# A change to a kernel

A Trainium2 kernel in raw Bass. Each change is traced through the code before it is run; then its result is given, and at the end why.

## The inputs

From the reference program:

~~~python
D_MODEL = 1024
BATCH = 1
SEQ = 512
DEPTH = 2
CHUNK = 64
Q_BLOCK = 128
MLA_HEADS = 8
MLA_NOPE = 64
MLA_ROPE = 32
MLA_V = 64
Q_LORA = 384
KV_LORA = 256
ROPE_THETA = 10000.0
FOX_HEADS = 8
FOX_HEAD_DIM = 64
CONV_CHANNELS = 512
CONV_WIDTH = 31
FFN_HIDDEN = -(-8 * D_MODEL // (3 * 256)) * 256
N_BRANCHES = 3
RMS_EPS = 1e-6
LN_EPS = 1e-5
IN_SIZES = (
    Q_LORA,
    KV_LORA,
    MLA_ROPE,
    FOX_HEADS * FOX_HEAD_DIM,
    FOX_HEADS * FOX_HEAD_DIM,
    FOX_HEADS * FOX_HEAD_DIM,
    FOX_HEADS,
    2 * CONV_CHANNELS,
    N_BRANCHES * D_MODEL,
)
IN_WIDTH = int(sum(IN_SIZES))
IN_SPLITS = [int(v) for v in np.cumsum(IN_SIZES)[:-1]]
kernel_name = "hybrid_mla_fox_conformer_gated"
~~~

The reference program's inputs, by name, type and shape:

~~~text
x: float32 [1, 512, 1024]
positions: int32 [1, 512]
norm_mix_g: float32 [2, 1024]
w_in: float32 [2, 1024, 6312]
b_gate: float32 [2, 3072]
q_norm_g: float32 [2, 384]
w_uq: float32 [2, 384, 768]
kv_norm_g: float32 [2, 256]
w_ukv: float32 [2, 256, 1024]
b_forget: float32 [2, 8]
dw_kernel: float32 [2, 31, 512]
dw_bias: float32 [2, 512]
conv_ln_g: float32 [2, 512]
conv_ln_b: float32 [2, 512]
w_bo_a: float32 [2, 512, 1024]
w_bo_b: float32 [2, 512, 1024]
w_bo_c: float32 [2, 512, 1024]
w_out: float32 [2, 1024, 1024]
norm_ffn_g: float32 [2, 1024]
w_ffn_gate: float32 [2, 1024, 2816]
w_ffn_up: float32 [2, 1024, 2816]
w_ffn_down: float32 [2, 2816, 1024]
final_norm_g: float32 [1024]
~~~

## The kernel

This version passes the check below. Parts that the changes do not touch are left out, as marked.

~~~python
from contextlib import ExitStack, contextmanager
import numpy as np
import concourse.bass as bass
from concourse import mybir
F32 = mybir.dt.float32
F32R = mybir.dt.float32r
BF16 = mybir.dt.bfloat16
I32 = mybir.dt.int32
ALU = mybir.AluOpType
ACT = mybir.ActivationFunctionType
AX_X = mybir.AxisListType.X
P = 128
DEPTH, D, T = 2, 1024, 512
DT = D // P
TT = T // P
Q_LORA, KV_LORA = 384, 256
NOPE, ROPE, VDIM, HEADS = 64, 32, 64, 8
PAIRS = HEADS // 2
CONV, TAPS = 512, 31
CT = CONV // P
FFN = 2816
FT = FFN // P
THETA = 10000.0
RMS_EPS, LN_EPS = 1e-6, 1e-5
MLA_SCALE = (NOPE + ROPE) ** -0.5
FOX_SCALE = NOPE ** -0.5
CHUNK_MASK = 64
MASKED = -1e30
C_Q = 0
C_KV = C_Q + Q_LORA
C_KR = C_KV + KV_LORA
C_QB = C_KR + ROPE
C_KB = C_QB + HEADS * NOPE
C_VB = C_KB + HEADS * NOPE
C_F = C_VB + HEADS * NOPE
C_CONV = C_F + HEADS
C_GATE = C_CONV + 2 * CONV
IN_WIDTH = C_GATE + 3 * D
PARAMS = (("norm_mix_g", 8), ("norm_ffn_g", 8), ("b_gate", 24), ("q_norm_g", 3), ("kv_norm_g", 2), ("dw_bias", 4),
          ("conv_ln_g", 4), ("conv_ln_b", 4))
R_MIX, R_FFN, R_BG, R_Q, R_KV, R_DWB, R_LNG, R_LNB = (sum(n for _, n in PARAMS[:i]) for i in range(8))
ROWS = sum(n for _, n in PARAMS)
G_ROWS = [DEPTH * sum(n for _, n in PARAMS[:i]) + (DT if i else 0) for i in range(8)]
PARAM_ROWS = DEPTH * ROWS + DT
MISC = 2 * ROPE + HEADS
CONV_CH, LAT_CH, UP_CH, QKV_CH, MERGE_CH, OUT_CH, FFN_CH, DOWN_CH = 8, 8, 8, 12, 48, 8, 44, 24
CHUNKS = CONV_CH + LAT_CH + UP_CH + QKV_CH + MERGE_CH + OUT_CH + FFN_CH + DOWN_CH
TILES = 8 + 6 + 14 + 12 + 48 + 8 + 44 + 8
EVENTS = 8 + 8 + 15 + 12 + 48 + 8 + 44 + 24
EVACS = TILES - 8
BANKS = 4
SCORE_BANKS = 3
STEPS = 2 * HEADS * TT
RAW, SPLIT = 4, 2
DOWN_K = (8, 8, 6)
RAW_CREDIT, EVAC_CREDIT, EXP_CREDIT, TURN_CREDIT, O_CREDIT, STD_CREDIT = RAW, BANKS, SCORE_BANKS, 2, 1, 1
CONV_TAPS = (0, 0, 1, 1, 2, 2, 3, 3)
UP_TAPS = (1, 1, 0, 0, 0, 0, 1, 1)
LN_TURNS = 3
PASS2_TURNS = D // P // 2
SWISH = ((), (0, 1, 2), (3,), ())
OC_LOW = ((), (0, 1), (2,), (3,))
FEED = ("v0", "q0", "k0", "v1", "q1", "k1", "v2", "q2", "k2", "v3", "q3", "k3", "g0", "g1", "g2", "g3", "g4", "g5")
FEED_STEPS = (4, 3, 3, 4, 3, 4, 3, 4, 3, 3, 4, 3, 4, 3, 4, 3, 4, 3)
FEED_END = [sum(FEED_STEPS[:n + 1]) - 1 for n in range(len(FEED))]
FEED_UNITS = [u for n in FEED_STEPS for u in {3: (3, 3, 2), 4: (2, 2, 2, 2)}[n]] + [3, 3]
GATES_AHEAD = 3
V_TURN_STEPS = {12: 0, 20: 1, 28: 2, 36: 3}
PASS1 = [(3, c) for c in range(4)] + [(j, c) for j in range(GATES_AHEAD) for c in (2, 3)] + [(j, c) for j in range(4, 8) for c in range(4)]
PASS1_TAPS = [3, 3, 2, 2] + [1] * 6 + [3, 3, 2, 2]
STEP_TAPS = [1 + (g % 3 == 1) if g < 62 else 0 for g in range(64)]
TAP_LIST = [(0, k) for k in range(sum(CONV_TAPS) + sum(UP_TAPS))]
# ... lines 73 to 75 left out
P_AT = (0, P, 3 * P, 6 * P)
FOX_ORDER = ((0, 0, 0), (1, 0, P), (0, 3, 2 * P), (1, 3, 6 * P), (0, 1, 0), (1, 1, 2 * P), (0, 2, 4 * P), (1, 2, 7 * P))
CUM_ROWS = 32 + HEADS
P_T_STEP = 3 * P
P_T_SIZE = 3 * P_T_STEP + T
CHUNK_LIST = (
# ... lines 82 to 92 left out
RING_COUNTS = [16 * sum(c[3] for c in CHUNK_LIST[i::RAW]) for i in range(RAW)]
SQUARES, FEEDS = 5 + CT + 2 * DT, 5 + CT + DT + DT + FT + DT
LAT_AT = {2: (0, 1), 3: (2,), 4: (3, 4)}
LAST = (len(PASS1) + 16 + 8 + FFN // P * 2 + 8) % BANKS
UP_TILES = (2, 2, 1, 1, 2, 2, 0, TT)
UP_EVENTS = (2, 2, 1, 1, 2, 2, 1, TT)
HALVES = [(i + ROPE // 2) % ROPE for i in range(ROPE)]
LAT, CONVS, UP, QKV, MERGE, MERGE2, OUT, FF, DOWN = 0, 8, 16, 24, 36, 68, 84, 92, 136
X_BLOCKS = 4
WARM = (8, 4)
X_TILES = DT // X_BLOCKS
X_COPIES = (4, 5, 3, 2, 6, 7)
X_EARLY = 2
OWN = 1 + 4 + 2 + STEPS + DT + 1 + FT
TWO_PI = 2 * np.pi
ROUND = 1.5 * 2.0 ** 23
PI_PARTS = (6.28125, 4058 / 2.0 ** 21, 3.0199160e-7)
PI_DOWN = 3.1415925
def split_views(kind, size, to, of):
    H = ROPE // 2
    if kind == "misc":
        a = of[:, 0:4 * (ROPE + HEADS)].rearrange("p (k c) -> p k c", k=4)
        b = to[:, 0:4 * MISC].rearrange("p (k c) -> p k c", k=4)
        return [(b[:, :, 0:ROPE], a[:, :, 0:ROPE]), (b[:, :, ROPE:ROPE + H], a[:, :, H:ROPE]),
                (b[:, :, ROPE + H:2 * ROPE], a[:, :, 0:H]), (b[:, :, 2 * ROPE:MISC], a[:, :, ROPE:ROPE + HEADS])]
    return [(to[:, 0:size], of[:, 0:size])]
def step_of(g):
    pair, s = g // 8, g % 8
    return (pair, s // 4, s % 4, P_AT[s % 4]) if pair < PAIRS else (pair, *FOX_ORDER[s])
def score_slot(g):
    return (g + 2) % SCORE_BANKS
def tile_of(t, j):
    return t[:, bass.ds(j, 1), :].rearrange("p a t -> p (a t)")
class Count:
    def __init__(self, start=0):
        self.n, self.dyn = start, 0
    def add(self, by=1):
        self.n += by
        return self.value
    @property
    def value(self):
        return self.dyn + self.n
@contextmanager
def repeat(eng, times, per):
    with eng.Fori(0, times) as i:
        old = [(c, c.n, c.dyn) for c, _ in per]
        for c, by in per:
            if by:
                c.dyn = c.dyn + i * by
        yield i
        for (c, by), (_, n, _) in zip(per, old):
            assert c.n - n == by, f"a turn adds {c.n - n}, not {by} ({[k for k, (q, _) in enumerate(per) if q is c]})"
        for (c, by), (_, n, dyn) in zip(per, old):
            c.n, c.dyn = n + by * times, dyn
def layers(per):
    for l in range(DEPTH):
        old = [c.n for c, _ in per]
        yield l
        for (c, by), n in zip(per, old):
            assert l == DEPTH - 1 or c.n - n == by, f"a layer adds {c.n - n}, not {by}"
def trunk(nc, dram, out):
    KB = 1024
    base = nc.sbuf_base + (-nc.sbuf_base) % 64
    free = [base]
    def at(name, off, shape, dt=F32):
        return nc.alloc_sbuf_tensor_at(name, shape, dt, offset=off)
    def sb(name, shape, dt=F32):
        size = int(np.prod(shape[1:])) * (2 if dt == BF16 else 4)
        t = at(name, free[0], shape, dt)
        free[0] += size + (-size) % 32
        assert free[0] <= nc.sbuf_usable_end, (name, free[0] - nc.sbuf_usable_end)
        return t
# ... lines 165 to 177 left out
    out_g = [at(f"out_g{i}", u_off + 2 * i * KB, [P, T]) for i in range(4)]
    c_off = free[0]
    c_acc = sb("c_acc", [P, CT, T])
    ones = sb("ones", [P, P])
    ident = sb("ident", [P, P])
    ident_b = sb("ident_b", [P, P], BF16)
    mask_b = sb("mask_b", [P, P], BF16)
    params = sb("params", [P, PARAM_ROWS])
    par = sb("par", [P, ROWS + DT])
    dwk = sb("dwk", [P, CT, DEPTH * TAPS])
    dwk_l = sb("dwk_l", [P, CT, TAPS])
    b_f = sb("b_f", [P, DEPTH])
    exp_sink = sb("exp_sink", [P, 1])
    b_l = sb("b_l", [P, 1])
    eps_t = sb("eps_t", [P, 3])
    neg_max = sb("neg_max", [P, 4])
    row_sum = sb("row_sum", [P, 4])
    row_inv = sb("row_inv", [P, 4])
    std_col = sb("std_col", [P, TT])
    rstd_col = sb("rstd_col", [P, TT])
    cum_x = sb("cum_x", [P, T], F32R)
    head_col = sb("head_col", [P, PAIRS])
    r0 = free[0]
    free[0] += 91 * KB
    assert free[0] <= nc.sbuf_usable_end, free[0] - nc.sbuf_usable_end
    q_t = at("q_t", r0, [P, HEADS, T])
    k_t = at("k_t", r0 + 16 * KB, [P, HEADS, T])
    v_n = at("v_n", r0 + 32 * KB, [P, TT, HEADS * VDIM])
    oa_hi = at("oa_hi", r0 + 40 * KB, [P, PAIRS, T], F32R)
    oa_lo = at("oa_lo", r0 + 48 * KB, [P, PAIRS, T], F32R)
    ob_hi = at("ob_hi", r0 + 56 * KB, [P, PAIRS, T], F32R)
    ob_lo = at("ob_lo", r0 + 64 * KB, [P, PAIRS, T], F32R)
    p_b = at("p_b", r0 + 72 * KB, [P, 10 * P])
    p_t = [at(f"p_t{e}", r0 + 77 * KB + 4 * e * P_T_SIZE, [P, TT * P_T_STEP + 3 * P]) for e in range(2)]
    o_raw = at("o_raw", tmp_off + 4 * KB, [P, T])
    c_hi = at("c_hi", r0 + 40 * KB, [P, 5, T], F32R)
    c_lo = at("c_lo", r0 + 50 * KB, [P, 5, T], F32R)
    rstd_q = at("rstd_q", r0 + 60 * KB, [P, T])
    rstd_kv = at("rstd_kv", r0 + 62 * KB, [P, T])
    lat_sq = [at(f"lat_sq{i}", r0 + (64 + 2 * i) * KB, [P, T]) for i in range(2)]
    lat_acc = at("lat_acc", r0 + 68 * KB, [P, T])
    lat_std = at("lat_std", r0 + 70 * KB, [P, T])
    kv_std = at("kv_std", c_off + 2 * KB, [P, T])
    c_raw = at("c_raw", r0 + 72 * KB, [P, 5, T])
    rope_t = at("rope_t", r0 + 72 * KB, [P, 4, T])
    misc_t = at("misc_t", r0 + 82 * KB, [P, T])
    f_sum = at("f_sum", r0 + 88 * KB, [P, T])
    head_of = at("head_of", tmp_off + 6 * KB, [P, PAIRS, P], F32R)
    key_a = at("key_a", r0 + 84 * KB, [P, T])
    key_b = at("key_b", r0 + 86 * KB, [P, T])
# ... lines 228 to 255 left out
    with ExitStack() as ctx:
        bank = [ctx.enter_context(nc.psum_tensor(f"bank{i}", [P, 512], F32)) for i in range(8)]
# ... lines 258 to 260 left out
        def sem(name):
            return ctx.enter_context(nc.semaphore(name))
# ... lines 263 to 267 left out
        evac_act = sem("evac_act")
        rope_put = sem("rope_put")
        rope_turned = sem("rope_turned")
        lat_ready = sem("lat_ready")
        pool_own = sem("pool_own")
# ... lines 273 to 287 left out
        cum_ready = sem("cum_ready")
        cum_zero = sem("cum_zero")
        cum_hi = sem("cum_hi")
        cum_put = sem("cum_put")
        kr_ready = sem("kr_ready")
        kr_put = sem("kr_put")
# ... lines 294 to 296 left out
        mask_put = sem("mask_put")
# ... lines 298 to 301 left out
        turn_done = sem("turn_done")
        turn_out = sem("turn_out")
# ... lines 304 to 340 left out
        def passed(eng):
            eng.sem_inc(wait_held, 1)
        block = ctx.enter_context(nc.Block())
        @block.sync
        def _(sp):
            n = [0]
            freed = Count()
            def load(*parts):
                slot = n[0] % RAW
                sp.wait_ge(lo_done, freed.add())
                passed(sp)
                for to, src in parts:
                    sp.dma_start(to(raw[slot]), src).then_inc(raw_ready[slot], 16)
                n[0] += 1
            def block_of(w, row, k_tiles, col):
                src = w[bass.ds(row, k_tiles * P), bass.ds(col, P)].rearrange("(k p) c -> p k c", p=P)
                load((lambda r: r[:, 0:k_tiles * P].rearrange("p (k c) -> p k c", k=k_tiles), src))
            w_in, w_out, w_gate, w_up, w_down = (dram[k] for k in ("w_in", "w_out", "w_ffn_gate", "w_ffn_up", "w_ffn_down"))
            w_bo = [dram[k] for k in ("w_bo_a", "w_bo_b", "w_bo_c")]
            def x_block(i):
                cols = slice(i * X_TILES * P, (i + 1) * X_TILES * P)
                sp.dma_start(x_rows[:, :, cols], dram["x"][:, cols].rearrange("(t p) c -> p t c", p=P)).then_inc(in_x[i], 16)
            for l in layers([(freed, CHUNKS)]):
# ... lines 364 to 371 left out
                if l == 0:
# ... lines 373 to 377 left out
                    sp.dma_start(dw_rows[0:DEPTH * TAPS, :], dram["dw_kernel"]).then_inc(in_dw, 16)
                    sp.dma_start(pos_i[:], dram["positions"].broadcast_to([P, T])).then_inc(in_pos, 16)
                    with nc.allow_non_contiguous_dma("16 biases"):
                        sp.dma_start(b_f[2 * ROPE:MISC, :], dram["b_forget"].rearrange("l h -> h l")).then_inc(in_bf, 16)
# ... lines 382 to 393 left out
                def heads_of(w, row, k_tiles, width, col, cols, b):
                    parts = []
                    for k in range(k_tiles):
                        src = w[bass.ds(row + k * P, P), 4 * b * width:(4 * b + 4) * width].rearrange("p (h c) -> p h c", c=width)
                        to = lambda r, k=k: r[:, 4 * cols * k:4 * cols * (k + 1)].rearrange("p (h c) -> p h c", h=4)
                        parts.append((to, src[:, :, col:col + cols]))
                    load(*parts)
# ... lines 401 to 409 left out
                for at_n, name in enumerate(FEED[:QKV_CH]):
                    block_of(w_in, row, DT, C_QB + "qkv".index(name[0]) * HEADS * NOPE + int(name[1]) * P)
                for g in range(2 * GATES_AHEAD):
                    block_of(w_in, row, DT, C_GATE + g % 2 * D + g // 2 * P)
# ... lines 414 to 437 left out
            sp.wait_ge(put_done, TT * 16)
        @block.gpsimd
        def _(pool):
            sq, zero, stat = Count(DT), Count(), Count()
            pv, evac, fed, ohi, ol = Count(), Count(EVAC_CREDIT), Count(DT), Count(O_CREDIT), Count(O_CREDIT)
            own, fz, rt = Count(), Count(), Count()
            def clear(acc):
                nc.gpsimd.memset(acc[:], 0.0).then_inc(acc_zero, 1)
                pool.wait_ge(acc_zero, zero.add())
            def add_square(acc, ring, i):
                pool.wait_ge(sq_ready, sq.add())
                nc.gpsimd.tensor_tensor(acc[:], acc[:], ring[i % 2][:], ALU.add).then_inc(sq_added, 1)
                pool.wait_ge(sq_added, sq.value)
            def pair_low(pair):
                hi_out, lo_out = (oa_hi, ob_hi)[pair // PAIRS], (oa_lo, ob_lo)[pair // PAIRS]
                pool.wait_ge(o_hi_done, ohi.add())
                nc.gpsimd.tensor_tensor(lo_out[:, pair % PAIRS, :], o_raw[:], hi_out[:, pair % PAIRS, :].bitcast(F32),
                                        ALU.subtract).then_inc(o_lo_done, 1)
                pool.wait_ge(o_lo_done, ol.add())
                passed(pool)
            for s, credit in ((lo_done, RAW_CREDIT), (evac_done, EVAC_CREDIT), (exp_done, EXP_CREDIT),
                              (turn_out, TURN_CREDIT), (o_hi_done, O_CREDIT), (o_lo_done, O_CREDIT), (std_ready, STD_CREDIT),
                              (sq_ready, DT), (sq_added, DT)):
                pool.sem_inc(s, credit)
            nc.gpsimd.memset(ones[:], 1.0).then_inc(zero_ok, 1)
            nc.gpsimd.memset(eps_t[:, 0:1], RMS_EPS).then_inc(zero_ok, 1)
            nc.gpsimd.memset(eps_t[:, 1:2], LN_EPS).then_inc(zero_ok, 1)
            nc.gpsimd.memset(eps_t[:, 2:3], RMS_EPS / MLA_SCALE ** 2).then_inc(zero_ok, 1)
            nc.gpsimd.memset(u_pad[:, :, 0:TAPS - 1], 0.0).then_inc(zero_ok, 1)
            for l in layers([(sq, SQUARES), (zero, 5), (stat, 6), (pv, HEADS),
                                      (evac, EVACS), (fed, FEEDS), (ohi, HEADS), (ol, HEADS), (own, 2), (fz, 1), (rt, 2)]):
                pool.wait_ge(stat_done, stat.add())
                passed(pool)
# ... lines 471 to 479 left out
                F = slice(2 * ROPE, MISC)
                pool.wait_ge(evac_done, evac.add(6))
                passed(pool)
                nc.gpsimd.tensor_scalar(key_a[F, :], misc_t[F, :], b_l[F, :], 0.0, ALU.add, ALU.min).then_inc(forget_m, 1)
                nc.gpsimd.tensor_scalar(misc_t[F, :], misc_t[F, :], b_l[F, :], None, ALU.add).then_inc(pool_own, 1)
                pool.wait_ge(forget_m, fz.add())
                passed(pool)
                nc.gpsimd.tensor_scalar(f_sum[F, :], key_a[F, :], 2.0, None, ALU.mult).then_inc(pool_own, 1)
                pool.wait_ge(pool_own, own.add(2))
                nc.gpsimd.tensor_tensor(f_sum[F, :], f_sum[F, :], misc_t[F, :], ALU.subtract).then_inc(forget_z, 1)
                pool.wait_ge(forget_z, fz.value)
                M = slice(NOPE + ROPE, NOPE + ROPE + TT)
                if l == 0:
                    pool.wait_ge(trig, 2)
                    pool.wait_ge(const_ok, 3)
                nc.gpsimd.memset(q_t[M, :, :], 0.0).then_inc(mask_zero, 1)
                nc.gpsimd.memset(k_t[M, :, :], 0.0).then_inc(mask_zero, 1)
                pool.wait_ge(mask_zero, 2 * (l + 1))
                half = ones[M, 0:CHUNK_MASK].unsqueeze(1).broadcast_to([TT, HEADS, CHUNK_MASK])
                for b in range(TT):
                    mine = ident[M, NOPE + ROPE + b:NOPE + ROPE + b + 1]
                    first, second = b * P, b * P + CHUNK_MASK
                    nc.gpsimd.tensor_scalar(q_t[M, :, first:first + CHUNK_MASK], half, mine, None, ALU.mult).then_inc(mask_put, 1)
                    nc.gpsimd.tensor_scalar(k_t[M, :, second:second + CHUNK_MASK], half, mine, MASKED, ALU.mult, ALU.mult).then_inc(mask_put, 1)
                pool.wait_ge(mask_put, 2 * TT * (l + 1))
                if l == 0:
                    nc.gpsimd.tensor_scalar(cum_x[:], ident[:].unsqueeze(1).broadcast_to([P, TT, P]), 0.0, None, ALU.mult).then_inc(cum_zero, 1)
                    pool.wait_ge(cum_zero, 1)
                    nc.gpsimd.memset(head_col[:], 0.0).then_inc(cum_zero, 1)
                    pool.wait_ge(cum_zero, 2)
                    for n in range(4):
                        first = 32 * n + n // 2
                        nc.gpsimd.tensor_copy(head_col[32 * n:32 * n + HEADS, :],
                                              ident[32 * n:32 * n + HEADS, first:first + HEADS:2]).then_inc(cum_zero, 1)
                        pool.wait_ge(cum_zero, 3 + n)
                pool.wait_ge(cum_ready, l + 1)
                passed(pool)
                for e in range(2):
                    nc.gpsimd.tensor_copy(cum_x[64 * e:64 * e + HEADS, :], f_sum[F, :]).then_inc(cum_hi, 1)
                    pool.wait_ge(cum_hi, 2 * l + 1 + e)
                nc.gpsimd.tensor_copy(head_of[:], head_col[:].unsqueeze(2).broadcast_to([P, PAIRS, P])).then_inc(cum_put, 1)
                pool.wait_ge(cum_put, 3 * l + 1)
                for e in range(2):
                    nc.gpsimd.tensor_tensor(cum_x[64 * e + 32:64 * e + CUM_ROWS, :], f_sum[F, :], cum_x[64:64 + HEADS, :].bitcast(F32),
                                            ALU.subtract).then_inc(cum_put, 1)
                    pool.wait_ge(cum_put, 3 * l + 2 + e)
                evac.add(CONV_CH + 2)
                for g in range(HEADS):
                    if g % 4 == 0:
                        pool.wait_ge(rope_turned, rt.add())
                    rows = slice(ROPE * (g % 4), ROPE * (g % 4 + 1))
                    nc.gpsimd.tensor_tensor(q_t[NOPE:NOPE + ROPE, g, :], rope_t[rows, g // 4 * 2, :],
                                            rope_t[rows, g // 4 * 2 + 1, :], ALU.add).then_inc(rope_put, 1)
                evac.add(12)
                for pair in range(2 * PAIRS):
                    if pair:
                        pair_low(pair - 1)
                pair_low(2 * PAIRS - 1)
                pool.wait_ge(pv_done, pv.add(HEADS))
                passed(pool)
                clear(ln_acc)
                for j in range(CT):
                    add_square(ln_acc, ln_sq, j)
                stat.add(2)
                pool.wait_ge(feed_lo, fed.add(5 + CT))
                passed(pool)
                clear(x_acc)
                for j in range(DT):
                    add_square(x_acc, x_sq, j)
                pool.wait_ge(stat_done, stat.add())
                passed(pool)
                clear(x_acc)
                for j in range(DT if l < DEPTH - 1 else DT - 1):
                    add_square(x_acc, x_sq, j)
                evac.add(EVACS - 20 - 8)
                fed.add(FEEDS - 5 - CT)
        @block.scalar
        def _(act):
            ev, evac, sqa, stat, own, lr = Count(), Count(EVAC_CREDIT), Count(DT), Count(), Count(), Count()
            mt, olo = Count(), Count(O_CREDIT)
            vt, mx, tn, pv, ohi, fl, kr, yr, fr, ce, co = (Count() for _ in range(11))
            rr = [Count() for _ in range(RAW)]
            def split(i):
                size, kind, _, dmas = CHUNK_LIST[i % CHUNKS]
                slot = i % RAW
                act.wait_ge(raw_ready[slot], rr[slot].add(16 * dmas))
                act.wait_ge(mm_done, ev.add(CHUNK_LIST[(i - 2) % CHUNKS][2]))
                last = None
                for to, of in split_views(kind, size, w_hi[i % SPLIT], raw[slot]):
                    last = nc.scalar.copy(to, of)
                last.then_inc(hi_done, 1)
            def feed(src, gain, hi, sq, i, first=False):
                nc.scalar.activation(hi, src, ACT.Copy, scale=gain).then_inc(feed_hi, 1)
                if not first:
                    act.wait_ge(sq_added, sqa.value - 1)
                    passed(act)
                sqa.add()
                nc.scalar.activation(sq[i % 2][:], src, ACT.Square).then_inc(sq_ready, 1)
            def root(std, size, eps, scale=1.0):
                act.wait_ge(stat_done, stat.add())
                nc.scalar.activation(std[:], stat_bank[:], ACT.Sqrt, scale=1.0 / (size * scale ** 2),
                                     bias=eps_t[:, eps:eps + 1]).then_inc(std_ready, 1)
            def row_squares(first, last):
                for t in range(first, last):
                    nc.scalar.activation(row_sq[:, t, :], x_rows[:, t, :], ACT.Square, accum_out=row_sum[:, t:t + 1]).then_inc(row_done, 1)
            def first_root():
                row_squares(2, TT)
                act.wait_ge(row_done, TT)
                nc.scalar.activation(std_col[:], row_sum[:], ACT.Sqrt, scale=1.0 / D, bias=eps_t[:, 0:1]).then_inc(col_std, 1)
            def first_rstd():
                act.wait_ge(stat_done, stat.add())
                nc.scalar.copy(rstd_x[:], stat_bank[:]).then_inc(std_ready, 1)
            def first_tables():
                act.wait_ge(par_turned, 2)
                nc.scalar.copy(params[:, DEPTH * DT:PARAM_ROWS], o_bank[:, DEPTH * DT:PARAM_ROWS])
                nc.scalar.copy(dwk[:], o_bank[:, P:P + CT * DEPTH * TAPS].rearrange("p (c k) -> p c k", c=CT)).then_inc(par_ok, 1)
            def angle_tables():
                act.wait_ge(angles, 2)
                nc.scalar.activation(cos_t[:], tmp[2][:], ACT.Sin).then_inc(trig, 1)
                nc.scalar.activation(sin_t[:], tmp[3][:], ACT.Sin, scale=const_sb[:, 3 * P + 1:3 * P + 2]).then_inc(trig, 1)
            def exp_table():
                nc.scalar.activation(exp_sink[:], eps_t[:, 0:1], ACT.Exp)
            def attention():
                def turn(g):
                    act.wait_ge(turn_done, tn.add())
                    if g % 8 == 0:
                        if g:
                            act.wait_ge(pv_done, pv.value)
                        pv.add()
                    _, e, q, _ = step_of(g)
                    to = p_t[e][:, q * P:q * P + (q + 1) * P_T_STEP].rearrange("p (k c) -> p k c", c=P_T_STEP)[:, :, 0:P]
                    nc.scalar.copy(to, t_bank[g % 2][:, 0:(q + 1) * P].rearrange("p (k q) -> p k q", q=P)).then_inc(turn_out, 1)
                def pair_out(pair):
                    hi_out = (oa_hi, ob_hi)[pair // PAIRS]
                    act.wait_ge(pv_done, ohi.add())
                    act.wait_ge(o_lo_done, olo.value)
                    olo.add()
                    nc.scalar.copy(o_raw[:], o_bank[:])
                    nc.scalar.copy(hi_out[:, pair % PAIRS, :], o_bank[:]).then_inc(o_hi_done, 1)
                for g in range(STEPS):
                    pair, s = g // 8, g % 8
# ... lines 621 to 652 left out
            def first_split(c):
                act.wait_ge(raw_ready[c], rr[c].add(16))
                nc.scalar.copy(w_hi[c][:], raw[c][:]).then_inc(hi_done, 1)
# ... lines 656 to 669 left out
            for l in layers([(ev, EVENTS), (evac, EVACS), (sqa, SQUARES), (stat, 6), (own, 1), (lr, 5), (mt, EVENTS), (olo, HEADS), (vt, PAIRS),
# ... lines 671 to 673 left out
                for c in range(LAT_CH):
# ... lines 675 to 685 left out
                    if c in (0, 1, 3, 4, 5):
                        act.wait_ge(evac_done, evac.add())
                        act.wait_ge(sq_added, sqa.value - 1)
                        sqa.add()
# ... lines 690 to 698 left out
                for c in range(CONV_CH):
                    split(CONVS + c + 2)
                    evac.add()
                    if c % 2 == 0:
                        act.wait_ge(evac_done, evac.value)
                        nc.scalar.activation(tmp[1][:], tmp[0][:], ACT.Sigmoid).then_inc(sig_done, 1)
                    if c == 1:
# ... lines 706 to 712 left out
                    if 3 <= c < 7:
                        if c == 3:
                            act.wait_ge(kr_ready, kr.add())
                        nc.scalar.copy(k_t[NOPE:NOPE + ROPE, 2 * c - 6:2 * c - 4, :],
                                       key_a[0:ROPE, :].unsqueeze(1).broadcast_to([ROPE, 2, T])).then_inc(kr_put, 1)
                mt.add(LAT_CH + CONV_CH)
                for c in range(UP_CH):
# ... lines 720 to 743 left out
                for m, (j, c) in enumerate(PASS1):
# ... lines 745 to 750 left out
                    if c < 2:
                        act.wait_ge(evac_done, evac.value)
                        nc.scalar.activation(gate[c][:], tmp[c][:], ACT.Sigmoid,
                                             bias=par[:, R_BG + c * DT + j:R_BG + c * DT + j + 1]).then_inc(sig_done, 1)
# ... lines 755 to 775 left out
                def pass2(i, turn=0):
                    for c in range(4):
                        split(MERGE2 + 4 * turn + c + 2)
                        evac.add()
                        e = c // 2
                        if c % 2 == 0:
                            act.wait_ge(evac_done, evac.value)
                            nc.scalar.activation(gate[e][:], tmp[e][:], ACT.Sigmoid,
                                                 bias=par[:, bass.ds(i * 2 + (R_BG + 2 * DT + e), 1)]).then_inc(sig_done, 1)
                        else:
                            act.wait_ge(y_ready, yr.add())
                            nc.scalar.copy(tile_of(y_hi, i * 2 + e), y_sum[e][:]).then_inc(feed_hi, 1)
# ... lines 788 to 790 left out
                with repeat(act, 2, [(ev, 4), (evac, 4), (sqa, 4), *((r, 16) for r in rr)]) as i:
                    for c in range(4):
                        split(OUT + c + 2)
                        act.wait_ge(evac_done, evac.add())
                        j = i * 4 + c
                        feed(tile_of(x_t, j), par[:, bass.ds(j + R_FFN, 1)], tile_of(h_hi, j), x_sq, c)
                def hidden(i, first=False):
                    for c in range(4):
                        split(FF + c + 2)
                        if first and c == 0:
                            root(x_std, D, 0)
                        evac.add()
                        if c % 2 == 0:
                            act.wait_ge(evac_done, evac.value)
                            nc.scalar.activation(tmp[1][:], tmp[0][:], ACT.Sigmoid).then_inc(sig_done, 1)
                        else:
                            act.wait_ge(ff_ready, fr.add())
                            nc.scalar.copy(tile_of(f_hi, i * 2 + c // 2), tmp[2][:]).then_inc(feed_hi, 1)
# ... lines 809 to 811 left out
                for i in range(2):
                    for c in range(12):
# ... lines 814 to 816 left out
                        if c % 3 == 2:
                            act.wait_ge(evac_done, evac.add())
                            j = i * 4 + c // 3
                            if not last:
# ... lines 821 to 837 left out
        def _(dve):
# ... lines 839 to 842 left out
            def mine(ins):
                ins.then_inc(dve_own, 1)
                dve.wait_ge(dve_own, own.add())
            def mine_later(ins):
                ins.then_inc(dve_own, 1)
                own.add()
            def mine_now():
                dve.wait_ge(dve_own, own.value)
            def split(i):
                size, kind = CHUNK_LIST[i % CHUNKS][:2]
                dve.wait_ge(hi_done, hi.add())
                h, last = w_hi[i % SPLIT], None
                for (to, of), (part, _) in zip(split_views(kind, size, w_lo[i % SPLIT], raw[i % RAW]),
                                               split_views(kind, size, h, raw[i % RAW])):
                    last = nc.vector.tensor_tensor(to, of, part.bitcast(F32), ALU.subtract)
                last.then_inc(lo_done, 1)
            tiles = [0]
            def tile_ready():
                dve.wait_ge(mm_done, mm.add())
                tiles[0] += 1
                return (tiles[0] - 1) % BANKS
            def evacuated(ins):
                ins.then_inc(evac_done, 1)
                out_n.add()
            def evacuated_here():
                dve.wait_ge(evac_done, out_n.value)
            def scaled(to, b, by, rows=slice(0, P), scale=None):
                if scale is None:
                    return nc.vector.tensor_tensor(to, s_bank[b][rows, :], by[rows, :], ALU.mult)
                return nc.vector.scalar_tensor_tensor(to, s_bank[b][rows, :], scale, by[rows, :], ALU.mult, ALU.mult)
            def feed_low(src, gain, h, lo):
                dve.wait_ge(feed_hi, fh.add())
                if gain is None:
                    ins = nc.vector.tensor_tensor(lo, src, h.bitcast(F32), ALU.subtract)
                else:
                    ins = nc.vector.scalar_tensor_tensor(lo, src, gain, h.bitcast(F32), ALU.mult, ALU.subtract)
                ins.then_inc(feed_lo, 1)
            def factor(root_t, to):
                dve.wait_ge(std_ready, std.add())
                nc.vector.reciprocal(to[:], root_t[:]).then_inc(rstd_ready, 1)
                dve.wait_ge(rstd_ready, rst.add())
                passed(dve)
            def part_of_factor(n, root_t, to):
                if n == 0:
                    dve.wait_ge(std_ready, std.add())
                part = slice(n * P, (n + 1) * P)
                ins = nc.vector.reciprocal(to[:, part], root_t[:, part])
                if n == 3:
                    ins.then_inc(rstd_ready, 1)
                    dve.wait_ge(rstd_ready, rst.add())
            last_tile = [None]
            def tap(c, k):
                if taps.n % (CT * TAPS):
                    dve.wait_ge(tap_done, taps.value - (last_tile[0] not in (None, c)))
                last_tile[0] = c
                if k == 0:
                    ins = nc.vector.tensor_scalar(c_acc[:, c, :], u_pad[:, c, 0:T], dwk_l[:, c, 0:1],
                                                  par[:, R_DWB + c:R_DWB + c + 1], ALU.mult, ALU.add)
                else:
                    ins = nc.vector.scalar_tensor_tensor(c_acc[:, c, :], u_pad[:, c, k:k + T], dwk_l[:, c, k:k + 1],
                                                         c_acc[:, c, :], ALU.mult, ALU.add)
                ins.then_inc(tap_done, 1)
                taps.add()
            def attention():
                def normalise(g):
                    n = g % 4
                    _, _, q, p_at = step_of(g)
                    dve.wait_ge(exp_done, ex.add())
                    mine(nc.vector.reciprocal(row_inv[:, n:n + 1], row_sum[:, n:n + 1]))
                    p = p_b[:, p_at:p_at + (q + 1) * P]
                    nc.vector.tensor_scalar(p, p, row_inv[:, n:n + 1], None, ALU.mult).then_inc(norm_done, 1)
# ... lines 914 to 951 left out
            def first_split(i):
                dve.wait_ge(hi_done, hi.add())
                nc.vector.tensor_tensor(w_lo[i][:], raw[i][:], w_hi[i][:].bitcast(F32), ALU.subtract).then_inc(lo_done, 1)
            copied = iter(X_COPIES)
            def copy_x():
                j = next(copied)
                nc.vector.tensor_copy(x_t[:, j, :], x_bank[j][:]).then_inc(x_ready, 1)
# ... lines 959 to 967 left out
                def step(ins):
                    ins.then_inc(table_step, 1)
                    dve.wait_ge(table_step, steps.add())
# ... lines 971 to 995 left out
            def first_factor():
                dve.wait_ge(col_std, 1)
                nc.vector.reciprocal(rstd_col[:], std_col[:]).then_inc(rstd_ready, 1)
                dve.wait_ge(rstd_ready, rst.add())
                nc.vector.tensor_tensor(x_diag[:].rearrange("p (t q) -> p t q", t=TT), ident[:].unsqueeze(1).broadcast_to([P, TT, P]),
                                        rstd_col[:].unsqueeze(2).broadcast_to([P, TT, P]), ALU.mult).then_inc(diag_ready, 1)
                for _ in range(2):
                    copy_x()
                split(LAT + 3)
                dve.wait_ge(std_ready, std.add())
            def layer_params(l):
                for (_, rows), g, r in zip(PARAMS, G_ROWS, (R_MIX, R_FFN, R_BG, R_Q, R_KV, R_DWB, R_LNG, R_LNB)):
                    nc.vector.tensor_copy(par[:, r:r + rows], params[:, bass.ds(l * rows + g, rows)])
                nc.vector.tensor_copy(par[:, ROWS:ROWS + DT], params[:, bass.ds(l * DT + DT, DT)])
                nc.vector.tensor_copy(b_l[2 * ROPE:MISC, :], b_f[2 * ROPE:MISC, bass.ds(l, 1)])
                mine(nc.vector.tensor_copy(dwk_l[:], dwk[:, :, bass.ds(l * TAPS, TAPS)]))
            for l in layers([(hi, CHUNKS), (mm, EVENTS), (out_n, EVACS), (own, OWN), (taps, CT * TAPS), (sg, 4 + 24 + 22),
# ... lines 1013 to 1046 left out
                F = slice(2 * ROPE, MISC)
# ... lines 1048 to 1076 left out
                for c in range(UP_CH):
                    if c == 6:
                        mm.add()
                    for m in range(UP_TILES[c]):
# ... lines 1081 to 1086 left out
                        if c < 4:
# ... lines 1088 to 1092 left out
                            passed(dve)
                            nc.vector.stream_shuffle(turned, turned, HALVES).then_inc(rope_turned, 1)
                        else:
                            if m == 1:
# ... lines 1097 to 1221 left out
        def _(pe):
# ... lines 1223 to 1225 left out
            ea = Count()
            def products(bank_t, rows, slot, cols, m, k_tiles, rhs, k0, first, last, fresh, first_x):
                for k in range(k_tiles):
                    if first_x and k in (2, 4):
                        turn_x(k // X_TILES + 1)
                    w = slice(k * cols + m * P, k * cols + m * P + rows)
                    a, b = rhs(k0 + k)
                    if fresh:
                        pe.wait_ge(feed_lo, fl.value + (k0 + k + 1))
                    for p, (wt, x) in enumerate(((w_hi, a), (w_hi, b), (w_lo, a))):
                        ins = nc.tensor.matmul(bank_t[0:rows, :], wt[slot][:, w], x,
                                               start=first and k == 0 and p == 0, stop=last and k == k_tiles - 1 and p == 2)
                return ins
            def chunk(i, rhs, tiles=1, k_tiles=DT, cols=P, k0=0, first=True, last=True, rows=P, fresh=False,
                      bank_free=None, first_x=False):
                pe.wait_ge(lo_done, lo.add())
                for m in range(tiles):
                    if first:
                        if bank_free:
                            bank_free(m)
                        else:
                            pe.wait_ge(evac_done, ev.add())
                        nt[0] += 1
                    products(s_bank[(nt[0] - 1) % BANKS], rows, i % SPLIT, cols, m, k_tiles, rhs, k0, first, last,
                             fresh and m == 0, first_x).then_inc(mm_done, 1)
            h = lambda k: (h_hi[:, k, :], h_lo[:, k, :])
            def statistic(src, n_sq):
                pe.wait_ge(sq_added, sqa.add(n_sq))
                pe.wait_ge(std_ready, std.value)
                nc.tensor.matmul(stat_bank[:], ones[:], src[:], start=True, stop=True).then_inc(stat_done, 1)
                std.add()
            def value_chunk(i, k, bank_free):
                pe.wait_ge(lo_done, lo.add())
                for t in range(TT):
                    if k == 0:
                        bank_free(t)
                        nt[0] += 1
                    q = slice(t * P, (t + 1) * P)
                    a, b = c_hi[:, 3 + k, q], c_lo[:, 3 + k, q]
                    for p, (x, wt) in enumerate(((a, w_hi), (b, w_hi), (a, w_lo))):
                        ins = nc.tensor.matmul(s_bank[(nt[0] - (1 if k == 0 else TT - t)) % BANKS][:], x, wt[i % SPLIT][:, 0:HEADS * VDIM],
                                               start=k == 0 and p == 0, stop=k == 1 and p == 2)
                    if k == 1:
                        ins.then_inc(mm_done, 1)
                if k == 0:
                    ins.then_inc(mm_done, 1)
            def attention(l, rhs):
                fed = ev.value + EVAC_CREDIT
                units = [(n, k) for n in range(len(FEED) + 1) for k in range(DT)]
                def latent_logits(g):
                    _, e, q, _ = step_of(g)
                    head, rows, w = 2 * (g // 8) + e, NOPE + ROPE + TT, (q + 1) * P
                    pe.wait_ge(exp_done, ex.add())
                    nc.tensor.matmul(s_bank[score_slot(g)][:, 0:w], q_t[0:rows, head, q * P:w], k_t[0:rows, head, 0:w],
                                     start=True, stop=True).then_inc(score_done, 1)
                def fox_logits(g):
                    pair, q = g // 8 - PAIRS, step_of(g)[2]
                    if g % 8 == 0:
                        pe.wait_ge(evac_done, fed + FEED.index(f"k{pair}") + 1)
                        pe.wait_ge(cum_put, 3 * (l + 1))
                    ex.add()
                    pe.wait_ge(exp_done, ex.add())
                    w = (q + 1) * P
                    b = [s_bank[score_slot(g + e)] for e in range(2)]
                    for e in range(2):
                        rows = slice(NOPE * e, NOPE * (e + 1))
                        nc.tensor.matmul(b[e][:, 0:w], q_t[rows, 2 * pair, q * P:w], k_t[rows, 2 * pair, 0:w], start=True, stop=True)
                    for e in range(2):
                        rows = slice(64 * e, 64 * e + CUM_ROWS)
                        nc.tensor.matmul(b[e][:, 0:w], head_of[rows, pair, :], cum_x[rows, 0:w], start=False, stop=True, skip_group_check=True)
                    for e in range(2):
                        nc.tensor.matmul(b[e][:, q * P:w], ident_b[:], mask_b[:], start=False, stop=True,
                                         skip_group_check=True).then_inc(score_done, 1)
                def logits(g):
                    if g < STEPS // 2:
                        latent_logits(g)
                    elif g % 2:
                        fox_logits(g - 1)
                def unit():
                    n, k = units.pop(0)
                    bank_t = feed_bank[n % 2] if n < len(FEED) else s_bank[0]
                    if k == 0:
                        pe.wait_ge(lo_done, lo.add())
                        if n == 0:
                            pe.wait_ge(std_ready, std.value)
                        if n == len(FEED):
                            pe.wait_ge(exp_done, ex.value + 1)
                        pe.wait_ge(evac_done, fed + max(n - 1, 0))
                        ev.add()
                    w = slice(k * P, (k + 1) * P)
                    a, b = rhs(k)
                    for p, (wt, x) in enumerate(((w_hi, a), (w_hi, b), (w_lo, a))):
                        ins = nc.tensor.matmul(bank_t[:], wt[(QKV + n) % SPLIT][:, w], x, start=k == 0 and p == 0,
                                               stop=k == DT - 1 and p == 2, skip_group_check=True)
                    if k == DT - 1:
                        ins.then_inc(mm_done, 1)
                def turn(g):
                    _, _, q, p_at = step_of(g)
                    pe.wait_ge(norm_done, nm.add())
                    pe.wait_ge(turn_out, to.value - 1)
                    to.add()
                    for k in range(q + 1):
                        at_k = p_at + k * P
                        ins = nc.tensor.transpose(t_bank[g % 2][:, k * P:(k + 1) * P], p_b[:, at_k:at_k + P], ident[:])
                    ins.then_inc(turn_done, 1)
                def turn_fox_values(v):
                    pe.wait_ge(evac_done, fed + FEED.index(f"v{v}") + 1)
                    pe.wait_ge(o_hi_done, pairs_in.value)
                    vr.add()
                    for t in range(TT):
                        ins = nc.tensor.transpose(o_bank[:, t * P:(t + 1) * P], tmp[v % 2][:, t * P:(t + 1) * P], ident[:])
                    ins.then_inc(vt_done, 1)
                def values(pair, ago):
                    pe.wait_ge(o_hi_done, pairs_in.value)
                    pairs_in.add()
                    pe.wait_ge(v_ready, vr.value)
                    pe.wait_ge(turn_out, to.value - ago)
                    for k in range(TT):
                        for e in range(2):
                            head = 2 * (pair % PAIRS) + e
                            ins = nc.tensor.matmul(o_bank[e * VDIM:(e + 1) * VDIM, k * P:T], v_n[:, k, head * VDIM:(head + 1) * VDIM],
                                                   p_t[e][:, k * (P_T_STEP + P):k * P_T_STEP + T], start=(k == 0), stop=True,
                                                   skip_group_check=True)
                    ins.then_inc(pv_done, 1)
                pe.wait_ge(const_ok, 3)
                pe.wait_ge(evac_done, ev.value + EVAC_CREDIT)
                pe.wait_ge(evac_act, ea.value - 1)
                pe.wait_ge(rope_put, rp.add(HEADS))
                pe.wait_ge(kr_put, krp.add(4))
                pe.wait_ge(mask_put, 2 * TT * (l + 1))
                logits(0)
                nt[0] = 1
# ... lines 1358 to 1370 left out
                while units:
                    unit()
                values(2 * PAIRS - 1, 0)
            def turn_x(i):
                pe.wait_ge(in_x[i], 16)
                for j in range(i * X_TILES, (i + 1) * X_TILES):
                    if j >= 6:
                        pe.wait_ge(x_early, j - 5)
                    for t in range(TT):
                        ins = nc.tensor.transpose(x_bank[j][:, t * P:(t + 1) * P], x_rows[:, t, j * P:(j + 1) * P], ident[:])
                    ins.then_inc(x_turned, 1)
            def turn_params():
                pe.wait_ge(in_par, 16 * len(PARAMS))
                pe.wait_ge(x_ready, 4)
                nc.tensor.transpose(o_bank[:, 0:PARAM_ROWS], par_rows[0:PARAM_ROWS, :], ident[0:PARAM_ROWS, 0:PARAM_ROWS])
                pe.wait_ge(in_dw, 16)
                R = DEPTH * TAPS
                for c in range(CT):
                    ins = nc.tensor.transpose(o_bank[:, P + c * R:P + (c + 1) * R], dw_rows[0:R, c * P:(c + 1) * P], ident[0:R, 0:R])
                ins.then_inc(par_turned, 1)
            def warm(times):
                for _ in range(times):
                    nc.tensor.matmul(s_bank[1][:, 0:P], ones[:], ones[:], start=True, stop=True)
# ... lines 1394 to 1402 left out
            for l in layers([(lo, CHUNKS), (ev, EVACS), (ea, 8), (fl, FEEDS), (sqa, SQUARES), (std, 5), (ex, STEPS),
                                    (nm, STEPS), (to, STEPS), (pairs_in, HEADS), (vr, PAIRS), (rp, HEADS), (krp, 4)]):
                chunk(0, h, fresh=True, first_x=(l == 0))
                fl.add(DT)
# ... lines 1407 to 1432 left out
                def after_dense(t):
                    pe.wait_ge(evac_done, ev.value + (EVAC_CREDIT - 3 + t))
                    ea.add()
                def after_queries(t):
                    pe.wait_ge(evac_act, ea.value - 3 + t)
                    ev.add()
# ... lines 1439 to 1473 left out
                def hidden(first=False):
                    for c in range(4):
                        chunk(FF + c, h, fresh=(first and c == 0))
                        if first and c == 0:
                            fl.add(DT)
                            statistic(x_acc, DT)
# ... lines 1480 to 1483 left out
                def turn_out_tile(j):
                    pe.wait_ge(out_tile, j + 1)
                    if j == 0:
                        pe.wait_ge(std_ready, std.value)
                    if j == 4:
                        pe.wait_ge(out_copied, TT)
                    for t in range(TT):
                        ins = nc.tensor.transpose(bank[TT + t][:, j % 4 * P:(j % 4 + 1) * P], out_g[j % 4][:, t * P:(t + 1) * P], ident[:])
                    ins.then_inc(out_turned, 1)
# ... lines 1493 to 1512 left out
def kernel(**inputs):
# ... lines 1514 to 1537 left out
    for name, a in arrays.items():
        dram[name[3:]] = nc.dram_tensor(name, a.shape, mybir.dt.from_np(a.dtype), kind="ExternalInput").ap()
    out = nc.dram_tensor("out_x", (T, D), F32, kind="ExternalOutput").ap()
# ... lines 1541 to 1544 left out
~~~

## The check

Each version is built for the chip and then run in the instruction-level simulator with its race detector on. The run must end, and the outputs must be finite and agree with the reference within bounds. A version can fail by a data race, a semaphore race, a deadlock, NaN or inf, wrong values, a read of memory that it has not written, or a refusal by the build. The simulator fills memory that was never written with NaN and refuses most reads of bytes that still belong to an earlier tile.

## Change 1, to the kernel above

~~~diff
--- before.py
+++ after.py
@@ -196,7 +196,7 @@
     std_col = sb("std_col", [P, TT])
     rstd_col = sb("rstd_col", [P, TT])
     cum_x = sb("cum_x", [P, T], F32R)
-    head_col = sb("head_col", [P, PAIRS])
+    head_col = sb("head_col", [P, 32])
     r0 = free[0]
     free[0] += 91 * KB
     assert free[0] <= nc.sbuf_usable_end, free[0] - nc.sbuf_usable_end
@@ -501,15 +501,22 @@
                     first, second = b * P, b * P + CHUNK_MASK
                     nc.gpsimd.tensor_scalar(q_t[M, :, first:first + CHUNK_MASK], half, mine, None, ALU.mult).then_inc(mask_put, 1)
                     nc.gpsimd.tensor_scalar(k_t[M, :, second:second + CHUNK_MASK], half, mine, MASKED, ALU.mult, ALU.mult).then_inc(mask_put, 1)
-                pool.wait_ge(mask_put, 2 * TT * (l + 1))
+                evac.add(CONV_CH + 2)
+                for g in range(HEADS):
+                    if g % 4 == 0:
+                        pool.wait_ge(rope_turned, rt.add())
+                    rows = slice(ROPE * (g % 4), ROPE * (g % 4 + 1))
+                    nc.gpsimd.tensor_tensor(q_t[NOPE:NOPE + ROPE, g, :], rope_t[rows, g // 4 * 2, :],
+                                            rope_t[rows, g // 4 * 2 + 1, :], ALU.add).then_inc(rope_put, 1)
+                pool.wait_ge(rope_put, HEADS * (l + 1))
                 if l == 0:
                     nc.gpsimd.tensor_scalar(cum_x[:], ident[:].unsqueeze(1).broadcast_to([P, TT, P]), 0.0, None, ALU.mult).then_inc(cum_zero, 1)
                     pool.wait_ge(cum_zero, 1)
-                    nc.gpsimd.memset(head_col[:], 0.0).then_inc(cum_zero, 1)
+                    nc.gpsimd.memset(head_col[:, 0:PAIRS], 0.0).then_inc(cum_zero, 1)
                     pool.wait_ge(cum_zero, 2)
                     for n in range(4):
                         first = 32 * n + n // 2
-                        nc.gpsimd.tensor_copy(head_col[32 * n:32 * n + HEADS, :],
+                        nc.gpsimd.tensor_copy(head_col[32 * n:32 * n + HEADS, 0:PAIRS],
                                               ident[32 * n:32 * n + HEADS, first:first + HEADS:2]).then_inc(cum_zero, 1)
                         pool.wait_ge(cum_zero, 3 + n)
                 pool.wait_ge(cum_ready, l + 1)
@@ -517,19 +524,12 @@
                 for e in range(2):
                     nc.gpsimd.tensor_copy(cum_x[64 * e:64 * e + HEADS, :], f_sum[F, :]).then_inc(cum_hi, 1)
                     pool.wait_ge(cum_hi, 2 * l + 1 + e)
-                nc.gpsimd.tensor_copy(head_of[:], head_col[:].unsqueeze(2).broadcast_to([P, PAIRS, P])).then_inc(cum_put, 1)
+                nc.gpsimd.tensor_copy(head_of[:], head_col[:, 0:PAIRS].unsqueeze(2).broadcast_to([P, PAIRS, P])).then_inc(cum_put, 1)
                 pool.wait_ge(cum_put, 3 * l + 1)
                 for e in range(2):
                     nc.gpsimd.tensor_tensor(cum_x[64 * e + 32:64 * e + CUM_ROWS, :], f_sum[F, :], cum_x[64:64 + HEADS, :].bitcast(F32),
                                             ALU.subtract).then_inc(cum_put, 1)
                     pool.wait_ge(cum_put, 3 * l + 2 + e)
-                evac.add(CONV_CH + 2)
-                for g in range(HEADS):
-                    if g % 4 == 0:
-                        pool.wait_ge(rope_turned, rt.add())
-                    rows = slice(ROPE * (g % 4), ROPE * (g % 4 + 1))
-                    nc.gpsimd.tensor_tensor(q_t[NOPE:NOPE + ROPE, g, :], rope_t[rows, g // 4 * 2, :],
-                                            rope_t[rows, g // 4 * 2 + 1, :], ALU.add).then_inc(rope_put, 1)
                 evac.add(12)
                 for pair in range(2 * PAIRS):
                     if pair:
@@ -1282,7 +1282,6 @@
                     pair, q = g // 8 - PAIRS, step_of(g)[2]
                     if g % 8 == 0:
                         pe.wait_ge(evac_done, fed + FEED.index(f"k{pair}") + 1)
-                        pe.wait_ge(cum_put, 3 * (l + 1))
                     ex.add()
                     pe.wait_ge(exp_done, ex.add())
                     w = (q + 1) * P
@@ -1321,6 +1320,8 @@
                         ins.then_inc(mm_done, 1)
                 def turn(g):
                     _, _, q, p_at = step_of(g)
+                    if g == 7:
+                        pe.wait_ge(cum_put, 3 * (l + 1))
                     pe.wait_ge(norm_done, nm.add())
                     pe.wait_ge(turn_out, to.value - 1)
                     to.add()
~~~

### Trace

1. Hunks in order.
 - `head_col` grows from `[P, PAIRS]` to `[P, 32]`, so `r0` and everything placed from it moves.
 - GpSimd: `pool.wait_ge(mask_put, ...)` is removed. The eight rope additions (`rope_turned`, `rope_put`, `q_t` rows 64 to 95, `rope_t`) move ahead of the cum work and end in a wait on `rope_put`.
 - The memset, the copies and the `head_of` read now take `head_col[:, 0:PAIRS]`.
 - The old place of the rope block is emptied.
 - PE: `pe.wait_ge(cum_put, 3 * (l + 1))` leaves `fox_logits` and enters `turn` at `g == 7`.

2. Space. `head_col` was 16 bytes, padded to 32; now it is 128. Growth is 96 bytes, and 96 is a multiple of 32, so `r0` keeps its 32-byte alignment. The complete total depends on left-out allocations (lines 165 to 177) and cannot be formed. All views from `r0` move together. The memset writes columns 0 to 3, the copies write `[8, 4]` from `first:first + 8:2` (four columns), and `head_of` reads columns 0 to 3. No unwritten column is read.

3. Is the mask still complete before its reader? The mask additions write rows 96 to 99 of `q_t` and `k_t`; each layer makes 8 increments. PE still holds `pe.wait_ge(mask_put, 2 * TT * (l + 1))`, 8 then 16, before `logits(0)`. The rope additions write rows 64 to 95, so they do not meet the mask rows, and they read `rope_t`. Fox evacuations into `q_t` or `k_t` follow PE units issued after that wait. The removed wait leaves no uncovered reader among the printed lines.

4. Rope counts. Waits on `rope_turned` are 1, 2 in layer 0 and 3, 4 in layer 1, unchanged. `rope_put` reaches 8 and 16; the new wait asks for exactly `HEADS * (l + 1)`, and PE asks the same through `rp.add(HEADS)`. No wait has an ambiguous value.

5. What did the old order protect? Earlier, `rope_put` followed all of `cum_put`, so attention could not start before `f_sum` had been read. Now PE may begin after `rope_put` while GpSimd still reads `f_sum[F, :]`. `f_sum` is at r0+88 KiB to r0+90 KiB. `P_T_SIZE` = 3*384+512 = 1664, so `p_t[1]` starts at 77+6.5 = 83.5 KiB and spans 1920 floats, to 91 KiB. They overlap: could ScalarE's `turn` overwrite `f_sum`?

6. Run `to` by hand. Steps 0 to 3 have e=0, within `p_t[0]`, 77 to 84.5 KiB. Step 4: e=1, q=0, floats 0 to 127, 83.5 to 84 KiB. Step 5: floats 128 and 512 start the blocks, ending at 86 KiB. Step 6: blocks at 256, 640, 1024; the last covers 87.5 to 88 KiB, stopping exactly where `f_sum` begins. Step 7: blocks at 384, 768, 1152, 1536; 1152 is 88 to 88.5 KiB and 1536 is 89.5 to 90 KiB, both inside `f_sum`.

7. ScalarE writes step 7 only after `act.wait_ge(turn_done, tn.add())`, and PE's transpose 7 now follows `cum_put` at 3 or 6. The third `cum_put` comes from the last subtraction, itself behind waits on `cum_hi` and the two earlier values. So the overwrite is ordered after the last read.

8. `p_b` (72 to 77 KiB) and `p_t[0]` overlap `rope_t` (72 to 80 KiB). Attention waits for all eight `rope_put` first, so those reads are finished.

9. Are `cum_x` and `head_of` ready for `fox_logits`? Its first pair is g=32, past turn 7 on PE. `turn(7)` waits on full completion of both, in either layer. `head_of` occupies tmp_off+6 to +8 KiB; `o_raw` ends at +6 KiB, so they are disjoint. The printed early attention step reads `tmp[v % 2]` only. Evacuation lines of DVE in attention are left out.

10. Deadlock? `turn(7)` needs `cum_put`, which needs `cum_ready`. In the old code `rope_put`, hence attention's start, already required `cum_ready`, so it does not depend on attention. The new order needs `rope_turned` before `cum_put`. Only PE's waits on `cum_put` are printed; left-out DVE lines could contain another and are not guessed at. After `rope_put`, GpSimd waits on nothing from attention until `cum_put` is complete.

11. Engine rules. GpSimd operands stay in SBUF. The `cum_hi` copies follow waits. No pair of dependent Pool accesses lost its wait.

12. Forecast: no fault follows from the printed lines. The riskiest access is ScalarE's step 7 write to `p_t[1]` over `f_sum`, closed by the `cum_put` wait in `turn` at `g == 7`, the first overlapping step. What remains uncertain is the unseen space total, with 96 bytes added, and the unseen DVE lines.

Verdict before the run: it passes the check (chance of passing: 85 in 100).

### Result

The version passed the check. It also gave the right result on a Trainium2 chip.

## Why change 1 passed

A near version failed with a data race:

~~~text
RaceCondition: Single-core race (core 0)
WRITE(p_t1_101) without proper synchronization with prior op READ(f_sum_115) which is Pool instruction #50, but this WRITE is only synchronized with Pool instructions through #39.
Prior Instruction I-1151 :  PL TensorTensor wait:S[cum_put]>=2 out=[dt.float32r@cum_x_90_set+49152:[[512, 8], [1, 512]]] in=[dt.float32@f_sum_115_set+32768:[[512, 8], [1, 512]], dt.float32@cum_x_90_set+32768:[[512, 8], [1, 512]]] op=AluOpType.subtract  update:S[cum_put]++1
Current Instruction I-1668 : ACT TensorCopy wait:S[turn_done]>=8 out=[dt.float32@p_t1_101_set+384:[[1920, 128], [384, 4], [1, 128]]] in=[dt.float32@bank5_set:[[512, 128], [1, 512]]]  update:S[turn_out]++1
~~~

From that version to this one:

~~~diff
--- before.py
+++ after.py
@@ -1283,5 +1283,4 @@
                     if g % 8 == 0:
                         pe.wait_ge(evac_done, fed + FEED.index(f"k{pair}") + 1)
-                        pe.wait_ge(cum_put, 3 * (l + 1))
                     ex.add()
                     pe.wait_ge(exp_done, ex.add())
@@ -1322,4 +1321,6 @@
                 def turn(g):
                     _, _, q, p_at = step_of(g)
+                    if g == 7:
+                        pe.wait_ge(cum_put, 3 * (l + 1))
                     pe.wait_ge(norm_done, nm.add())
                     pe.wait_ge(turn_out, to.value - 1)
~~~

Moving the rope additions ahead of the cum work lets PE pass its `rope_put` wait while GpSimd still reads `f_sum`. `f_sum` lies at r0+88 to 90 KiB. `p_t[1]` lies at r0+83.5 to 91 KiB. ScalarE's copy for g=6 ends at 88 KiB; for g=7 its blocks start at floats 384, 768, 1152 and 1536, and the last two fall on 88 to 88.5 and 89.5 to 90 KiB.

The line that keeps it right is `pe.wait_ge(cum_put, 3 * (l + 1))` under `if g == 7:` in `turn`. ScalarE's copy waits on `turn_done`, so it follows that PE wait, and the third `cum_put` comes from the last subtraction that reads `f_sum`.

The near version had the wait only in `fox_logits`, first met at g=32. Its message names exactly this pair: I-1151, the subtraction with `cum_put>=2`, reads `f_sum`; I-1668, with `turn_done>=8` and output `+384:[[1920, 128], [384, 4], [1, 128]]`, is the g=7 copy in layer 0. It was synchronised with Pool only through #39, and the read is #50.

The rule, from the code and the message: bytes that one engine reads and another engine then overwrites need a semaphore path from the last read to the new write. Before the change, `rope_put` came after all of `cum_put` and gave that path.

The trace in hindsight. The forecast was right. Steps 5 to 7 decided it: the address overlap, the run of `to` up to the first colliding copy, and the moved wait. Recounted, their numbers hold, and the near version's message names the same copy and the same subtraction.

Step 10 is false in "Only PE's waits on `cum_put` are printed": GpSimd's waits `pool.wait_ge(cum_put, 3 * l + 1)` and `pool.wait_ge(cum_put, 3 * l + 2 + e)` are printed too.

Steps 2, 9 and 10 left doubts about left-out lines: the space total, DVE's attention lines and a possible cycle. The pass settles that the kernel builds, ends and shows no race in the simulator. Step 3's order of the Fox evacuations, and step 9's of turn 7 before g=32, also rest on left-out loop lines.

To carry over. When a producer's signal is moved ahead of other work on its engine, list the buffers that work still reads, compute which consumer step first writes over those bytes, and check that a wait stands at or before that step.
